# Transformer layers with mixing branches and seven-product block matmuls in feed-forward

A Trainium2 kernel in Tile, and a series of changes to it. Each change is traced through the code, then its result is given.

The kernel runs layers of feed-forward, mixing and feed-forward on 512 tokens of width 1024, multiplying on TensorE with each fp32 operand split into a high and a low part (`mm3`). Most gate and up columns are formed from 2×2 blocks with seven products: `sums` builds the input blocks in `st["r", i, j]`, and `BlockUnit` builds the weight blocks from streamed tiles and two `keep` tiles per depth slice. `gate_up` accumulates the products in shared PSUM banks `st["gb", ...]` and combines the partial sums in `st["c", i, j]`, where i is the token half and j is gate or up. `Queue` walks the jobs in order, fetching and splitting weights ahead of the matmuls. Tagged tile pools give the buffers, and tracked accesses to each tile supply the semaphores.

## The inputs

The reference program's inputs, by name, type and shape:

~~~text
x: float32 [1, 512, 1024]
mem: float32 [1, 256, 1024]
ffn1_pre_g: float32 [2, 1024]
ffn1_post_g: float32 [2, 1024]
ffn1_w_gate: float32 [2, 1024, 2816]
ffn1_w_up: float32 [2, 1024, 2816]
ffn1_w_down: float32 [2, 2816, 1024]
mix_pre_g: float32 [2, 1024]
mix_post_g: float32 [2, 1024]
w_in: float32 [2, 1024, 3592]
b_forget: float32 [2, 8]
mem_norm_g: float32 [1024]
w_mem_kv: float32 [2, 1024, 1024]
w_gate: float32 [2, 1024, 3072]
b_gate: float32 [2, 3072]
w_br_sb: float32 [2, 512, 1024]
w_br_fox: float32 [2, 512, 1024]
w_br_mem: float32 [2, 512, 1024]
w_out: float32 [2, 1024, 1024]
ffn2_pre_g: float32 [2, 1024]
ffn2_post_g: float32 [2, 1024]
ffn2_w_gate: float32 [2, 1024, 2816]
ffn2_w_up: float32 [2, 1024, 2816]
ffn2_w_down: float32 [2, 2816, 1024]
~~~

## The kernel

This version passes the check below. Parts that the changes do not touch are left out, as marked.

~~~python
import itertools
from contextlib import ExitStack, contextmanager
import concourse.bass as bass
import concourse.tile as tile
from concourse import mybir
from concourse.masks import make_identity
from concourse._compat import with_exitstack
F32 = mybir.dt.float32
F32R = mybir.dt.float32r
BF16 = mybir.dt.bfloat16
AF = mybir.ActivationFunctionType
ALU = mybir.AluOpType
AX = mybir.AxisListType
PSUM = bass.MemoryType.PSUM
P = 128
EPS = 1e-6
@with_exitstack
def kernel_body(
    ctx: ExitStack,
    tc: tile.TileContext,
    x: bass.AP,
    mem: bass.AP,
# ... lines 23 to 45 left out
):
    nc = tc.nc
    _, S, D = x.shape
    M = mem.shape[1]
    L = w_in.shape[0]
    NT = S // P
    ND = D // P
    MT = M // P
    HD = 64
    NP = 4
    NH = 8
    HEAD_ROWS = ((slice(0, HD), slice(HD, P), 0), (slice(HD, P), slice(0, HD), 1))
    NMH = 4
    NF = 22
    FC = 8
    NC = 2
    TRI = (0, 512, 896, 1152)
    TRIW = 1280
    QLO = (0, 128, 256, 256)
    cst = ctx.enter_context(tc.tile_pool(name="cst", bufs=1))
    sb = ctx.enter_context(tc.tile_pool(name="sb", bufs=1))
    ps = ctx.enter_context(tc.tile_pool(name="ps", bufs=1, space=PSUM))
    nc.scalar.preload_act_table_set("natural_log_exp_and_others")
    ident = cst.tile([P, P], F32, name="ident")
    make_identity(nc, ident)
    ident16 = ident[:].bitcast(BF16)[:, 1::2]
    eps_t = cst.tile([P, 1], F32, name="eps_t")
    nc.vector.memset(eps_t[:], D * EPS)
    one_t = cst.tile([P, 1], F32, name="one_t")
    nc.vector.memset(one_t[:], 1.0)
    causal16 = cst.tile([P, P], BF16, name="causal16")
    begins16 = cst.tile([P, S], BF16, name="begins16")
    sel = cst.tile([104, NH], F32, name="sel")
    def tmp(name):
        return sb.tile([P, S], F32, tag="f32t", bufs=5, name=name)
    BUFS = {"u": 2, "v": 6, "q": 2, "k": 2, "o": 8, "tri": 2, "raw": 4, "rs": 1, "cs": 1, "wh": 4, "wl": 4, "f": 4}
    def stile(shape, tag, name, dt=F32R):
        return sb.tile(shape, dt, tag=tag, bufs=BUFS[tag], name=name)
    def blk(tag, name):
        return stile([P, 2, S], tag, name)
    def pbank(tag, name):
        return ps.tile([P, S], F32, tag=tag, bufs=4, name=name)
    gain_srcs = (ffn1_pre_g, ffn1_post_g, mix_pre_g, mix_post_g, ffn2_pre_g, ffn2_post_g)
    memg = cst.tile([P, ND], F32, name="memg")
    nbgate = cst.tile([P, L, 3 * ND], F32, name="nbgate")
    bfor = cst.tile([NH, L], F32, name="bfor")
    nbfor = cst.tile([NH, L], F32, name="nbfor")
    def vectors():
        vecs, n = tmp("vecs"), L * 3 * ND
        nc.gpsimd.dma_start(vecs[0:ND, 0:P], mem_norm_g.rearrange("(d p) -> d p", p=P))
        nc.gpsimd.dma_start(vecs[0:n, P:2 * P], b_gate.rearrange("l (d p) -> (l d) p", p=P))
        yield 0.0
        pt = pbank("z", "vecs_t")
        nc.tensor.transpose(pt[:, 0:ND], vecs[0:ND, 0:P], ident[0:ND, 0:ND])
# ... lines 100 to 103 left out
    def gain_row(i, l, tag, name):
        t = stile([P, D], tag, name, F32)
        nc.sync.dma_start(t[:], gain_srcs[i][l:l + 1, :].broadcast_to([P, D]))
        return t
    def more_constants():
        later = tc.keep_in_program_order
        t0 = tmp("c0")
        later(nc.vector.memset(t0[:, :P], 0.0))
        nc.gpsimd.affine_select(out=t0[:, 256:256 + P], in_=t0[:, :P], pattern=[[-1, P]], compare_op=ALU.is_ge,
                                fill=-1e30, base=0, channel_multiplier=1)
        later(nc.vector.tensor_copy(causal16[:], t0[:, 256:256 + P]))
        t2, t3 = tmp("c2"), tmp("c3")
        later(nc.vector.memset(t2[:], 1.0))
        nc.gpsimd.affine_select(out=t3[:], in_=t2[:], pattern=[[-1, S]], compare_op=ALU.not_equal,
                                fill=0.0, base=S - P - 1, channel_multiplier=1)
        later(nc.vector.tensor_copy(begins16[:], t3[:]))
        t1 = tmp("c1")
        later(nc.vector.memset(t1[:104, :8], 0.0))
        for c in (0, 32, 64, 96):
            later(nc.vector.tensor_scalar(t1[c:c + 8, :8], ident[c:c + 8, c:c + 8], -1.0, None, ALU.mult))
        later(nc.vector.tensor_copy(sel[:], t1[:104, :8]))
        with nc.allow_non_contiguous_dma(reason="small vectors"):
# ... lines 126 to 128 left out
    def in_order(*engines):
# ... lines 130 to 135 left out
        for e in engines:
            prev = next((i for i in reversed(traced[:at]) if i.engine == e.engine), None)
            for i in traced[at:]:
                if i.engine == e.engine:
                    if prev is not None:
                        tc.add_manual_dep(i, prev.name, nosync, reason="in_order")
                    prev = i
    HALVES = (slice(0, S // 2), slice(S // 2, S))
    FULL = slice(0, S)
    def split(h_ap, l_ap, src, scale=None, later=False):
        if scale is None:
            both = [nc.scalar.copy(h_ap, src)]
            make = lambda: nc.vector.tensor_tensor(l_ap, src, h_ap.bitcast(F32), ALU.subtract)
        else:
            both = [nc.scalar.activation(h_ap, src, AF.Copy, scale=scale)]
            make = lambda: nc.vector.scalar_tensor_tensor(l_ap, src, scale, h_ap.bitcast(F32), ALU.mult, ALU.subtract)
        if later:
            return make
        both.append(make())
        if Q.pinned:
            for ins in both:
                tc.keep_in_program_order(ins)
    def log1p_exp(t, z, bias=0.0):
        nc.scalar.activation(t, z, AF.Exp, bias=bias)
        nc.vector.tensor_scalar(t, t, 2.0 ** 62, None, ALU.min)
        nc.scalar.activation(t, t, AF.Ln, bias=one_t[:t.shape[0]])
    def sigmoid_neg(t, z, bias):
        log1p_exp(t, z, bias=bias)
        nc.vector.scalar_tensor_tensor(t, z, bias, t, ALU.add, ALU.max)
        nc.scalar.activation(t, t, AF.Exp, scale=-1.0)
    def mm3(pt, lh, ll, rh, rl, start, stop, free=False):
        nc.tensor.matmul(pt, lh, rh, start=start, stop=False, skip_group_check=free)
        nc.tensor.matmul(pt, lh, rl, start=False, stop=False, skip_group_check=free)
        nc.tensor.matmul(pt, ll, rh, start=False, stop=stop, skip_group_check=free)
# ... lines 170 to 180 left out
    def quad_act(ts):
        return lambda k, c=FULL: (ts[k // 4][:, k % 4, 0, c], ts[k // 4][:, k % 4, 1, c])
    def list_act(ts):
        return lambda k, c=FULL: (ts[k][:, 0, c], ts[k][:, 1, c])
    PE_US = 1 / 2370.0
    class Unit:
        def __init__(self, src, k0, nk, c0, ncol, name, scale=None):
            self.tags, self.place = ("wh", "wl"), "raw"
            self.src, self.k0, self.nk, self.c0, self.ncol, self.name, self.scale = src, k0, nk, c0, ncol, name, scale
            self.h = self.raw = None
        def waits(self):
            return self.raw is None and self.h is None
        def ring(self):
            return self.place == "raw"
        def fetch(self):
            if not self.waits():
                return
            Q.fetched += self.ring()
            self.raw = stile([P, self.nk, self.ncol], self.place, "raw_" + self.name, F32)
            nc.sync.dma_start(self.raw[:], self.src[self.k0 * P:(self.k0 + self.nk) * P, self.c0:self.c0 + self.ncol]
                              .rearrange("(k p) c -> p k c", p=P))
        def load(self):
            if self.h is not None:
                return
            self.fetch()
            self.split_from(self.raw[:])
            self.loaded()
        def loaded(self):
            self.raw = None
            if self.ring():
                Q.fetched -= 1
            Q.fetch_ahead()
        def split_from(self, raw, **how):
            shape = [P, self.nk, self.ncol]
            if isinstance(self.tags, str):
                both = stile([P, 2] + shape[1:], self.tags, "w_" + self.name)
                self.h, self.l = both[:, 0], both[:, 1]
            else:
                self.h = stile(shape, self.tags[0], "wh_" + self.name)[:]
                self.l = stile(shape, self.tags[1], "wl_" + self.name)[:]
            return split(self.h, self.l, raw, scale=self.scale, **how)
    class BlockUnit(Unit):
        BLOCKS = ((0, 0), (1, 0), (0, 0), None, None, (0, 1), (1, 0))
        def __init__(self, n, src, rows, k0, nk, ncol, keep, name, pair=None):
            super().__init__(src, k0, nk, 0, ncol, name)
            self.n, self.rows, self.keep, self.fetched = n, rows, keep, False
            self.pair = pair
        def waits(self):
            return not self.fetched
        def ring(self):
            return self.BLOCKS[self.n] is not None
        def block(self, dst, b):
            r = (b[0] * self.rows + self.k0) * P
            src, c = (self.src, b[1] * self.ncol) if self.pair is None else (self.pair[b[1]], self.c0)
            return nc.sync.dma_start(dst, src[r:r + self.nk * P, c:c + self.ncol].rearrange("(k p) c -> p k c", p=P))
        def fetch(self):
            if self.fetched:
                return
            self.fetched = True
            if self.n == 2:
                tc.keep_in_program_order(self.block(self.keep.get(0, self.k0), (0, 1)))
            if self.n == 3:
                tc.keep_in_program_order(self.block(self.keep.get(1, self.k0), (1, 1)))
            if self.ring():
                Q.fetched += 1
                self.raw = stile([P, self.nk, self.ncol], "raw", "raw_" + self.name, F32)
                self.block(self.raw[:], self.BLOCKS[self.n])
        def load(self):
            if self.h is not None:
                return
            self.fetch()
            t = self.keep.get(0, self.k0) if self.n >= 2 else None
            b = self.keep.get(1, self.k0) if self.n >= 3 else None
            if self.n < 2:
                src = self.raw[:]
            elif self.n == 2:
                nc.vector.tensor_tensor(t, t, self.raw[:], ALU.subtract)
                src = t
            elif self.n == 3:
                nc.vector.tensor_tensor(t, b, t, ALU.subtract)
                src = t
            elif self.n == 4:
                src = b
            elif self.n == 5:
                nc.vector.tensor_tensor(b, b, self.raw[:], ALU.subtract)
                src = b
            else:
                ins = (t, self.raw[:]) if self.pair is None else (self.raw[:], t)
                nc.vector.tensor_tensor(t, *ins, ALU.subtract)
                src = t
            self.split_from(src)
            if self.ring():
                self.raw = None
                Q.fetched -= 1
            Q.fetch_ahead()
    class Keep:
        def __init__(self, make):
            self.make, self.got = make, {}
        def get(self, *key):
            if key not in self.got:
                self.got[key] = self.make(*key)
            return self.got[key]
    def wpair(src, ktiles, c0, name, scale=None):
        return [Unit(src, k, min(4, ktiles - k), c0, 256, f"{name}_{k}", scale) for k in range(0, ktiles, 4)]
    class Queue:
        AHEAD = 4
        def __init__(self):
            self.jobs, self.at, self.gen, self.hold = [], 0, None, False
            self.chains, self.t = [], 0.0
            self.fetched = 0
            self.pinned = False
            self.since = 0.0
        def add(self, units, run, ready=None):
            self.jobs.append((units, run, ready))
            return len(self.jobs)
        def step(self, limit):
            while True:
                if self.gen is None:
# ... lines 299 to 303 left out
                    for un in units:
                        un.load()
                    if not self.hold:
                        self.load_ahead()
# ... lines 308 to 314 left out
        def load_ahead(self, n=AHEAD):
            ahead, i = 0, self.at + 1
            while i < len(self.jobs) and ahead < n:
                for un in self.jobs[i][0]:
                    un.load()
                    ahead += 1
                i += 1
            self.hold = False
        def load_next(self, n):
            for units, _, _ in self.jobs[self.at + 1:]:
                for un in units:
                    if un.h is None:
                        if n == 0:
                            return
                        un.load()
                        n -= 1
        def fetch_ahead(self):
            for units, _, _ in self.jobs[self.at:]:
                for un in units:
                    if un.waits():
                        if un.ring() and self.fetched == BUFS["raw"]:
                            return
                        un.fetch()
        def until(self, n):
            while self.at < n and self.step(n) is not None:
                pass
        def past(self, n, us_, limit):
            self.until(n)
            while self.at == n and self.since < us_ and self.step(limit) is not None:
                pass
        def spawn(self, chain):
            self.chains.append([self.t, chain])
# ... lines 347 to 367 left out
    Q = Queue()
    hT = []
    hsave = nc.dram_tensor("hsave", (NT, P, D), F32, kind="Internal").ap()
    mn_saved = nc.dram_tensor("mn_saved", (2, P, ND, M), F32, kind="Internal").ap()
    HF = (slice(0, S), slice(S, D))
    FULL_D = slice(0, D)
    def new_h(name):
        hT[:] = [stile([P, D], "o", f"h{name}_{t}", F32) for t in range(NT)]
    assert D == 32 * 32
    RS = -16.0
# ... lines 378 to 392 left out
    class Sub:
        def __init__(self, name, g_post, g_pre, half, tag, slack=0.0):
            self.slack = slack
            self.name, self.g_post, self.g_pre, self.half, self.tag = name, g_post, g_pre, half, tag
            self.done, self.us = set(), []
        def ready(self, tiles):
            return lambda: self.done.issuperset(tiles)
        def begin(self):
            self.fs = [stile([P, D], "f", f"f{self.name}_{t}", F32) for t in range(NT)]
        def gains(self, quick=False):
# ... lines 403 to 416 left out
            self.sf, self.sh = ([sb.tile([P, 6], F32, tag="ns" + x, bufs=NT, name=f"n{x}{self.name}_{t}")
                                 for t in range(NT)] for x in "fh")
        def squared(self, src, st, a, junk):
            nc.scalar.activation(junk, src, AF.Square, accum_out=st[:, a:a + 1])
        def scaled(self, dst, src, hf):
            c = RS * (0.5 if self.half else 1.0)
            nc.vector.scalar_tensor_tensor(dst, src, c, self.gp[:, HF[hf]], ALU.mult, ALU.mult)
        def alloc(self):
            if not self.us:
                self.us = [stile([P, 4, 2, S], "u", f"us_{self.name}_{i}") for i in range(2)]
        def result(self, t, hf, src):
            sq = tmp(f"sq{self.name}_{t}_{hf}")
            self.squared(src, self.sf[t], hf, sq[:])
            self.scaled(self.fs[t][:, HF[hf]], src, hf)
        def last_part(self, t, hf, c, pt, i):
# ... lines 432 to 440 left out
            for hc in (HF[1 - hf], *(slice(HF[hf].start + p.start, HF[hf].start + p.stop) for p in HALVES)):
                nc.vector.scalar_tensor_tensor(h[:, hc], f[:, hc], r, h[:, hc], ALU.mult, ALU.add)
                nc.sync.dma_start(out[0, t * P:(t + 1) * P, hc], h[:, hc])
        def residual(self, t):
            r = rstd(self.sf[t], 0, 1)
            f, h = self.fs[t], hT[t]
            if self.g_pre is None:
                for c in HF:
                    nc.vector.scalar_tensor_tensor(h[:, c], f[:, c], r, h[:, c], ALU.mult, ALU.add)
                    nc.sync.dma_start(out[0, t * P:(t + 1) * P, c], h[:, c])
            else:
                nc.vector.scalar_tensor_tensor(h[:], f[:], r, h[:], ALU.mult, ALU.add)
                self.squared(h[:], self.sh[t], 0, f[:])
        def normed(self, t, parts=(FULL_D,)):
            r = rstd(self.sh[t], 0)
            for c in parts:
                nc.vector.scalar_tensor_tensor(self.fs[t][:, c], hT[t][:, c], r, self.gq[:, c], ALU.mult, ALU.mult)
        def turned(self, t):
            self.alloc()
            ts_ = slice(t * P, (t + 1) * P)
            for hf in range(2):
                pt = pbank("z", f"ut{self.name}_{t}_{hf}")
                for e in range(4):
                    d = 4 * hf + e
                    nc.tensor.transpose(pt[:, e * P:(e + 1) * P], self.fs[t][:, d * P:(d + 1) * P], ident[:])
                split(self.us[hf][:, :, 0, ts_], self.us[hf][:, :, 1, ts_],
                      pt[:].rearrange("p (e q) -> p e q", e=4), scale=RS)
            self.done.add(t)
        def chain(self, t):
            self.residual(t)
            if self.g_pre is not None:
                yield ("wait", W_H)
                self.normed(t)
                yield ("wait", W_U[t] + self.slack)
                self.turned(t)
                yield ("pe", 0.9)
    W_H, W_U = 4.8, (8.0, 7.0, 7.0, 5.7)
    TG = (0, 4, 8, 12)
    EARLY = NC * FC
    HR = ("o", "o", "o", "o", "o", "o", "tri", "tri")
    ORDER = (0, 2, 3, 4, 5, 1, 6)
    FIRST = (0, 1, 2, 3, 4, 5, 6)
    def ffn(l, src, wg, wu, wd, dst, name, spare, aside=None):
        hid, st = {}, {}
        hr = {}
        act = lambda k, c=FULL: quad_act(src.us)(k, c)
        def silu(f, pg):
            s = tmp(f"s{name}_{f}")
            nc.scalar.activation(s[:], pg[:], AF.Silu)
            return s
        def hidden(f, pg, pu):
            s = silu(f, pg) if pg is not None else st.pop(("silu", f))
            nc.vector.tensor_tensor(s[:], pu[:], s[:], ALU.mult)
            t = blk("q" if f < EARLY + 2 else "o", f"hid{name}_{f}")
            hid[f] = t[:, 0], t[:, 1]
            split(*hid[f], s[:])
            if f == NF - 1:
                tc.keep_in_program_order(nc.scalar.preload_act_table_set("natural_log_exp_and_others"))
        def pair(f):
            i = f // 2
            if i not in hr:
                hr[i] = stile([P, 2, S], HR[i], f"hr{name}_{i}", F32)
            return hr[i]
        def whole(i, j):
            t = st["r", i, j] = stile([P, 4, S // 2], "f", f"r{name}_{i}{j}", F32)
            nc.vector.tensor_tensor(t[:], src.us[j][:, :, 0, HALVES[i]].bitcast(F32),
                                    src.us[j][:, :, 1, HALVES[i]].bitcast(F32), ALU.add)
        def block_sum(n, to, a, b, op, tag):
            r = st["r", to // 10, to % 10][:]
            nc.vector.tensor_tensor(r, *(st["r", x // 10, x % 10][:] for x in (a, b)), op)
            st["a", n] = r, tag
        def parts_of(n):
            r, tag = st["a", n]
            t = stile([P, 2, 4, S // 2], tag, f"ag{name}_{n}")
            split(t[:, 0], t[:, 1], r)
            st["ag", n] = t
        def sums():
            whole(1, 0)
            whole(1, 1)
            block_sum(2, 11, 10, 11, ALU.add, "k")
            parts_of(2)
            yield
            whole(0, 0)
            block_sum(5, 10, 0, 10, ALU.subtract, "tri")
            block_sum(3, 0, 11, 0, ALU.subtract, "k")
            parts_of(3)
            yield
            whole(0, 1)
            block_sum(4, 1, 1, 0, ALU.subtract, "tri")
            parts_of(4)
            parts_of(5)
            yield
        def input_block(n, k, e):
            c = slice(e * P, (e + 1) * P)
            if n in (0, 1, 6):
                i = n // 6
                t, c = src.us[(0, 1, None, None, None, None, 1)[n]], slice(i * S // 2 + c.start, i * S // 2 + c.stop)
                return t[:, k, 0, c], t[:, k, 1, c]
            t = st["ag", n]
            return t[:, 0, k, c], t[:, 1, k, c]
        def seeds(tag, name, parts):
            banks = [pbank(tag, f"{name}_{e}") for e in range(len(parts))]
            for pt, part in zip(banks, parts):
                nc.scalar.copy(pt[:], part)
            return banks
        def gate_up(f, n, uns, last_of_top):
            seeded = ("gb", 1) in st if n == 1 else False
            if n in (0, 1, 2) and not seeded:
                st["gb", SUM[n]] = [pbank("mm", f"pt{name}_{f}_{n}_{e}") for e in range(2)]
            pts = st.pop(("gb", 1)) if n == 1 else st["gb", SUM[n]]
            opens, ends = n in (0, 1, 2), n in (1, 4, 6)
            for un in uns:
                for k in range(un.nk):
                    kk = un.k0 + k
                    for e in range(2):
                        mm3(pts[e][:], *input_block(n, kk, e), un.h[:, k], un.l[:, k], opens and kk == 0 and not seeded,
                            ends and kk == ND // 2 - 1, free=True)
                        yield 3 * S * PE_US
            i, j = TO[n]
            if n in (0, 2, 3, 6):
                st["c", i, j] = stile([P, 2, S], "f", f"c{name}_{f}_{i}{j}", F32)
            t = st["c", i, j]
            for e in range(2):
                if n == 6 or seeded:
                    nc.scalar.activation(t[:, e], pts[e][:], AF.Silu)
                elif n in (0, 2, 3):
                    nc.scalar.copy(t[:, e], pts[e][:])
                else:
                    nc.vector.tensor_tensor(t[:, e], t[:, e], pts[e][:], ALU.add)
            if n == 1 and not seeded:
                nc.scalar.activation(t[:], t[:], AF.Silu)
            if n == 4 and last_of_top == 1:
                st["gb", 1] = seeds("mm", f"pt{name}_{f}_1", [st["c", 0, 0][:, e] for e in range(2)])
            if n == 6 or n == last_of_top:
                u = st["c", i, 1]
                nc.vector.tensor_tensor(u[:], u[:], st["c", i, 0][:], ALU.mult)
                st["hid", f, i] = u
        def feature_major(f):
            for i in range(2):
                u = st.pop(("hid", f, i))
                for b in range(2):
                    f2 = f + 2 * b
                    pt = pbank("mm" if f == TG[-1] else "z", f"th{name}_{f2}_{i}")
                    for m in range(2):
                        for e in range(2):
                            nc.tensor.transpose(pt[:, (2 * m + e) * P:(2 * m + e + 1) * P],
                                                u[:, e, (2 * b + m) * P:(2 * b + m + 1) * P], ident[:])
                    yield 0.45
                    out_ = pt[:].rearrange("p (m q) -> p m q", m=2)
                    nc.scalar.copy(pair(f2)[:, :, HALVES[i]], out_)
        def group(f):
            order = FIRST if f == TG[0] else ORDER
            top = max((1, 4), key=order.index)
            keep = Keep(lambda i, k0: stile([P, 2, S], "v", f"kt{name}_{f}_{i}_{k0}", F32)[:])
            for n in order:
                uns = []
                for k in range(0, ND // 2, 2):
                    uns.append(BlockUnit(n, wg[l], ND // 2, k, 2, S, keep, f"t{name}_{f}_{n}_{k}", (wg[l], wu[l])))
                    uns[-1].c0 = f * P
                yield uns, (lambda n=n, uns=uns: gate_up(f, n, uns, top))
            yield [], lambda: feature_major(f)
        def park():
            if src.name != "x":
                for t in range(NT):
                    nc.sync.dma_start(hsave[t], hT[t][:])
        def halved(f, ug, uu, half):
            if half == 0:
                st["p"] = [pbank("mm", f"p{x}{name}_{f + m}") for x in "gu" for m in range(2)]
            else:
                Q.hold, Q.pinned = False, True
                Q.load_ahead()
                Q.pinned = False
                next(summed)
            c = HALVES[half]
            for uns, pts in ((ug, st["p"][:2]), (uu, st["p"][2:])):
                for low in (False, True):
                    for un in uns:
                        for k, (m, pt) in itertools.product(range(un.nk), enumerate(pts)):
                            kk, cols = un.k0 + k, slice(m * P, (m + 1) * P)
                            wh, wl = un.h[:, k, cols], un.l[:, k, cols]
                            ah, al = act(kk, c)
                            if low:
                                nc.tensor.matmul(pt[:, c], wh, al, start=False, stop=False, skip_group_check=True)
                                nc.tensor.matmul(pt[:, c], wl, ah, start=False, stop=kk == ND - 1, skip_group_check=True)
                            else:
                                nc.tensor.matmul(pt[:, c], wh, ah, start=kk == 0, stop=False, skip_group_check=True)
                            yield (1 + low) * S // 2 * PE_US
            if half == 1:
                for m in range(2):
                    hidden(f + m, st["p"][m], st["p"][2 + m])
        def gates(f, ug, ahead=False):
            st[f] = [pbank("mm", f"pg{name}_{f + m}") for m in range(2)]
            for m in range(2):
                yield from gemm(st[f][m][:], ug, m, act)
                if ahead:
                    st["silu", f + m], st[f][m] = silu(f + m, st[f][m]), None
        def ups(f, uu):
            for m in range(2):
                pu = pbank("mm", f"pu{name}_{f + m}")
                yield from gemm(pu[:], uu, m, act)
                hidden(f + m, st[f][m], pu)
        def down_out(t, hf, pt, seeded):
            if seeded:
                return pt
            f = dst.fs[t][:, HF[hf]]
            nc.vector.tensor_tensor(f, f, pt, ALU.add)
            return f
# ... lines 648 to 667 left out
        SUM = (0, 1, 2, 0, 2, 0, 0)
        TO = ((0, 0), (0, 0), (1, 1), (0, 1), (0, 1), (1, 1), (1, 0))
        def product(ci, n, uns):
            if n == 0 and ci == 0:
                dst.begin()
# ... lines 673 to 696 left out
        def products(ci):
            def make(i, k0):
                if k0 == 0:
                    st["bt", i] = stile([P, 2, 2, S], "k", f"bt{name}_{i}", F32)
                return st["bt", i][:, k0 // 2]
            keep, w = Keep(make), wd[l, ci * FC * P:(ci + 1) * FC * P]
            for n in ORDER:
                uns = [BlockUnit(n, w, FC // 2, k, 2, S, keep, f"d{name}_{ci}_{n}_{k}") for k in range(0, FC // 2, 2)]
                yield uns, (lambda n=n, uns=uns: product(ci, n, uns))
        marks, todo = {}, iter(())
        later = []
        def behind():
            for job in later:
                Q.add(*job)
            later.clear()
        def some(n):
            for one in itertools.islice(todo, n):
                Q.add(*one)
        def turns(f):
            *jobs, turn = group(f)
            later.append(turn)
            return iter(jobs)
        def downs(ci):
            Q.add([], lambda: iter(first_factor(ci, 0) or ()))
            return products(ci)
        ug, uu = (wpair(w[l], ND, EARLY * P, f"{x}{name}_{EARLY}") for x, w in (("g", wg), ("u", wu)))
        marks["early"] = ug + uu
        for un, place in zip(ug + uu, ("tri", "tri", (spare, spare), (spare, spare))):
            un.tags = place
        summed = sums()
        add_sums = lambda: Q.add([], lambda: iter(next(summed) or ()))
        Q.add(ug + uu, lambda: halved(EARLY, ug, uu, 0), src.ready((0, 1)))
        Q.add([], lambda: halved(EARLY, ug, uu, 1), src.ready(range(NT)))
        Q.add([], lambda: iter(park() or ()))
        marks["first"] = len(Q.jobs)
        pairs = [(wpair(wg[l], ND, f * P, f"g{name}_{f}"), wpair(wu[l], ND, f * P, f"u{name}_{f}")) for f in (18, 20)]
        add_sums()
        Q.add(pairs[0][0], lambda: gates(18, pairs[0][0], True))
        add_sums()
        todo = turns(TG[0])
        some(8)
        if name == "a0":
            Q.add([], vectors)
            Q.add([], lambda: iter(mem_stats() or ()))
        for g in TG[1:]:
            todo = turns(g)
            some(2)
            over, later[:] = later[1:], later[:1]
            behind()
            some(7)
            later[:] = over
        todo = downs(0)
        some(2)
        behind()
        some(1)
        Q.add(pairs[0][1], lambda: ups(18, pairs[0][1]))
        some(7)
        todo = downs(1)
        some(3)
        norm = aside() if aside is not None else None
        Q.add(pairs[1][0], lambda: gates(20, pairs[1][0]))
        some(4)
        if aside is not None:
            Q.add([], lambda: iter((next(norm),)))
        Q.add(pairs[1][1], lambda: ups(20, pairs[1][1]))
# ... lines 762 to 767 left out
        def reload():
            new_h(name)
            for t in range(NT):
                nc.sync.dma_start(hT[t][:], hsave[t] if src.name != "x" else x[0, t * P:(t + 1) * P, :])
        down(wd[l, f0 * P:], NF - f0, hact, down_out, f"d{name}", dst, marks, reload, carry=True)
        return marks
    def down(w, ktiles, act, emit, name, dst, marks, before=None, carry=False):
        PAIRS = ((0, 1), (2, 3))
        AFTER = {(0, 0): ((0, 1),), (0, 1): ((1, 1),), (1, 1): ((2, 1), (3, 1)), (2, 1): ((2, 0),), (2, 0): ((3, 0),)}
        banks = {}
        def seed(hf, ts):
            for t, b in AFTER.get((ts[0], hf), ()) if carry else ():
                parts = HALVES if halves(b, t) else (FULL,)
                banks[t, b] = [pbank("mm", f"p{name}_{b}_{t}_{i}") for i in range(len(parts))]
                for pt, c in zip(banks[t, b], parts):
                    nc.scalar.copy(pt[:, c], dst.fs[t][:, HF[b]][:, c])
        def halves(hf, t):
            return t == NT - 1 and dst.g_pre is None and hf == 0
        def tiles(uns, hf, ts, done=None):
            seeded = (ts[0], hf) in banks
            pts = [banks.pop((t, hf))[0] if seeded else pbank("mm", f"p{name}_{hf}_{t}") for t in ts]
            for un in uns:
# ... lines 790 to 799 left out
            for t, src in [(t, emit(t, hf, pt[:], seeded)) for t, pt in zip(ts, pts)]:
                dst.result(t, hf, src)
        def at_last(uns, hf, t):
            parts = [(c, pt) for c, pt in zip(HALVES, banks.pop((t, hf)))]
            for i, (c, pt) in enumerate(parts):
# ... lines 805 to 810 left out
                dst.last_part(t, hf, c, pt[:, c], i)
        def late(uns, hf, t):
            if halves(hf, t):
                yield from at_last(uns, hf, t)
# ... lines 815 to 821 left out
        uns = [[Unit(w, k, 2, hf * S, S, f"{name}_{i}_{k}") for k in range(0, ktiles, 2)] for i, hf in enumerate((0, 1, 0))]
        def first():
            for un in uns[1] + marks["next"][0]:
                un.load()
            if before is not None:
                before()
            dst.gains()
            yield from tiles(uns[0], 0, PAIRS[0])
        def second():
            again = iter(uns[2])
            yield from tiles(uns[1], 1, PAIRS[1], lambda: next(again).load())
# ... lines 833 to 840 left out
    mem_rstd = cst.tile([P, MT, 2], F32, name="mem_rstd")
    def mem_stats():
        for t in range(MT):
            raw, ss = stile([P, D], "v", f"mst{t}", F32), mem_rstd[:, t]
            nc.sync.dma_start(raw[:], mem[0, t * P:(t + 1) * P, :])
            nc.scalar.activation(raw[:], raw[:], AF.Square, accum_out=ss[:, 0:1])
            nc.vector.tensor_scalar(ss[:, 0:1], ss[:, 0:1], 1.0 / D, EPS, ALU.mult, ALU.add)
            nc.scalar.activation(ss[:, 1:2], ss[:, 0:1], AF.Ln)
            nc.scalar.activation(ss[:, 1:2], ss[:, 1:2], AF.Exp, scale=-0.5)
            nc.vector.tensor_scalar(ss[:, 0:1], ss[:, 0:1], ss[:, 1:2], None, ALU.mult)
            nc.vector.tensor_scalar(ss[:, 0:1], ss[:, 0:1], ss[:, 1:2], None, ALU.mult)
            nc.vector.tensor_scalar(ss[:, 0:1], ss[:, 0:1], -0.5, 1.5, ALU.mult, ALU.add)
            nc.vector.tensor_scalar(ss[:, 1:2], ss[:, 1:2], ss[:, 0:1], None, ALU.mult)
# ... lines 854 to 917 left out
    def vproj(un, act, t, pt):
        ts_ = slice(t * P, (t + 1) * P)
        for k in range(un.nk):
            kk = un.k0 + k
            ah, al = act(kk)
            mm3(pt[:, :un.ncol], ah[:, ts_], al[:, ts_], un.h[:, k], un.l[:, k], kk == 0, kk == ND - 1)
            yield 3 * un.ncol * PE_US
    def tri_tile(name):
        t = stile([P, 1 + 2 * TRIW // P, P], "tri", name)
        nc.gpsimd.memset(t[:, 0].bitcast(F32), 0.0)
        return t
    def tri_part(t, part, kt, lo=0):
        n = (1 + part) * TRIW // P if kt == NT - 1 else 1 + part * TRIW // P + TRI[kt] // P
        if lo:
            return t[:, 0:n + 1:n]
        return t[:, n:n + NT - kt]
    def attend(pv, j, value, tri, ot, name):
        r, rl, _ = HEAD_ROWS[j]
        for kt in range(NT):
# ... lines 937 to 945 left out
    def transposed(ptile, name):
        tri = tri_tile("pt" + name)
        for kt in range(NT):
            pt = pbank("z", f"pt{name}_{kt}")
            for i in range(kt, NT):
                nc.tensor.transpose(pt[:, i * P:(i + 1) * P], ptile[i][:, kt * P:(kt + 1) * P], ident[:])
            split(tri_part(tri, 0, kt), tri_part(tri, 1, kt), pt[:, kt * P:].rearrange("p (a b) -> p a b", b=P))
        return tri
    def stick_head(q, k, value, j, ot, name, late):
# ... lines 955 to 983 left out
        yield ("pe", 1.2)
    def fox_pre(q, k, j, hd, cs, name):
        r, ro, _ = HEAD_ROWS[j]
        rs_ = slice(ro.start, min(ro.stop, 104))
# ... lines 988 to 993 left out
    def fox_head(q, k, value, j, qk, ot, name, ahead):
        rc = slice(0, 104 if j == 0 else P)
        ptile, stats = {}, sb.tile([P, NT, 2], F32, tag="st", bufs=2, name="st" + name)
# ... lines 997 to 1022 left out
    def mem_head(q, ks, vs, hd, ot, name, begun):
        scale = P ** -0.5
        pts = []
        for i2 in range(NT // 2):
# ... lines 1027 to 1033 left out
            st = sb.tile([P, 4], F32, tag="st4", bufs=4, name=f"st{name}_{i2}")
# ... lines 1035 to 1067 left out
    W_MORE = {(0, 0): (-8.0, -1.5), (0, 1): (-0.7, -1.0), (1, 0): (0.8, 0.0), (1, 1): (0.5, -1.3),
# ... lines 1069 to 1071 left out
    W_K = 4.0
    FOX = (2, 3, 0, 1)
# ... lines 1074 to 1091 left out
    def mixing(l, src, ks, vs, values, dst):
        act = lambda k, c=FULL: quad_act(src.us)(k, c)
        st, marks = {}, {}
        def q_mem(c, un):
            for m in range(2):
                i = 2 * c + m
                pt = pbank("mm", f"pqm{l}_{i}")
                yield from gemm(pt[:], un, m, act)
                qm = blk("qk"[m], f"qm{l}_{i}")
                split(qm[:, 0], qm[:, 1], pt[:])
                st.setdefault("qm", []).append(qm)
        def v_gates(br, c, un):
            st["fl"] = sb.tile([P, NT, NH], F32, tag="fl", bufs=1, name=f"fl{l}")
# ... lines 1105 to 1133 left out
        def v_all(br, un):
            for t in range(NT):
                vt = stile([P, 4, 4, HD], "v", f"v{l}_{br}_{t}")
                st.setdefault(("v", br), []).append(vt)
                pt = pbank("mm", f"pv{l}_{br}_{t}")
                for un1 in un:
                    yield from vproj(un1, act, t, pt)
                split(vt[:, :, 0:4:3, :], vt[:, :, 1:3, :], pt[:].rearrange("p (a e c) -> p a e c", a=4, e=2))
        def proj(key, un, scale):
            nm = f"{key[0]}{l}_{key[1]}_{key[2]}"
            pt = pbank("mm", "p" + nm)
# ... lines 1145 to 1170 left out
        def project(br, p):
            base = br * 1536
            marks["before", br, p] = len(Q.jobs)
            for x, off, scale in (("q", 0, 0.125), ("k", 512, None)):
                un1 = Unit(w_in[l], 0, ND, base + off + p * P, P, f"{x}{l}_{br}_{p}")
                marks[br, p] = Q.add([un1], lambda x=x, un1=un1, scale=scale: proj((x, br, p), un1, scale))
                if (br, p, x) == (1, FOX[0], "q"):
                    Q.add([], lambda: forget_cumsum(l, st["fl"], st))
        def merge(br, w_br, dp, apart=False):
            ug = wpair(w_gate[l], ND, br * D + dp * 256, f"wg{l}_{br}_{dp}", scale=-1.0)
            ub = wpair(w_br[l], NP, dp * 256, f"wb{l}_{br}_{dp}")
            gate = {}
            def sigmoid(m):
                d = 2 * dp + m
                nm = f"{l}_{br}_{d}"
                pg = pbank("mm", "pg" + nm)
                yield from gemm(pg[:], ug, m, act)
                gate[m] = tmp("ga" + nm)
                sigmoid_neg(gate[m][:], pg[:], nbgate[:, l, br * ND + d:br * ND + d + 1])
# ... lines 1190 to 1238 left out
        def reload():
            dst.begin()
            new_h(f"m{l}")
            for i in range(NT):
                nc.sync.dma_start(hT[i][:], hsave[i])
# ... lines 1244 to 1250 left out
                def head(i):
                    Q.until(marks["qm", i // 2])
                    return mem_head(st["qm"][i], ks, vs, i, st["o", 2][i], f"m{l}_{i}",
                                    lambda: Q.until(marks["values"]))
                def part(g):
                    for kind, us_ in g:
                        yield (kind, us_)
                        if kind == "wait":
                            return
# ... lines 1260 to 1272 left out
            def stick(p, j):
                return stick_head(st["q", 0, p], st["k", 0, p], lambda kt: st["v", 0][kt][:, p], j, st["o", 0][p], f"s{l}_{p}_{j}",
                                  W_MORE.get((p, j), (0.0, 0.0)))
            def pre(at, j):
                if j == 2:
                    at, j = at + 1, 0
                p = FOX[at] if at < NP else None
                if (p, j) not in fx and ("k", 1, p) in st:
                    fx[p, j] = fox_pre(st["q", 1, p], st["k", 1, p], j, 2 * p + j, st["cs"], f"{l}_{p}_{j}")
            def fox(at, j):
                pre(at, j)
                p = FOX[at]
                return fox_head(st["q", 1, p], st["k", 1, p],
                                lambda kt: st["v", 1, p // 2][kt // 2][:, 2 * (kt % 2) + p % 2], j, fx[p, j], st["o", 1][p],
                                f"f{l}_{p}_{j}", lambda: pre(at, j + 1))
# ... lines 1288 to 1304 left out
    LAYERS = range(L)
# ... lines 1306 to 1311 left out
    def warm(n):
        for _ in range(n):
            tc.keep_in_program_order(nc.tensor.matmul(wps[:], wsb[:, 0:P], wsb[:, 0:S], start=True, stop=True))
    def begin():
# ... lines 1316 to 1342 left out
        def stats(t):
            sub.squared(hT[t][:], sub.sh[t], 0, sub.fs[t][:])
            return rstd(sub.sh[t], 0)
        def scaled(t, hf, r):
            nc.vector.scalar_tensor_tensor(sub.fs[t][:, HF[hf]], hT[t][:, HF[hf]], r, sub.spread[hf][:], ALU.mult, ALU.mult)
# ... lines 1348 to 1379 left out
        for t, us_ in ((2, 6.5), (3, 3.2)):
            yield ("wait", us_)
            sub.turned(t)
            yield ("pe", 0.9)
    def boundary(before, must, limit):
        Q.until(before["late"])
        Q.weave(None, limit, must)
# ... lines 1387 to 1409 left out
_INS = ['x', 'mem', 'ffn1_pre_g', 'ffn1_post_g', 'ffn1_w_gate', 'ffn1_w_up', 'ffn1_w_down',
# ... lines 1411 to 1413 left out
def kernel(**inputs):
# ... lines 1415 to 1419 left out
    for name in _INS:
        a = _np.ascontiguousarray(inputs[name])
        arrays[f"in_{name}_dram"] = a
        args.append(nc.dram_tensor(f"in_{name}_dram", a.shape, mybir.dt.from_np(a.dtype), kind="ExternalInput").ap())
    args.append(nc.dram_tensor("out_0_dram", (1, 512, 1024), F32, kind="ExternalOutput").ap())
# ... lines 1425 to 1429 left out
~~~

## The check

Each version is built for the chip and then run in the instruction-level simulator with its race detector on. The run must end, and the outputs must be finite and agree with the reference within bounds. A version can fail by a data race (a PSUM bank conflict among them), a semaphore race, a deadlock, NaN or inf, wrong values, a read of memory that it has not written, or a refusal by the build. The simulator fills memory that was never written with NaN and refuses most reads of bytes that still belong to an earlier tile. Tile gives a tile its slot at its first write; tiles of one tag take their slots in the order in which the code first writes them, while other ready work may be reordered; a deadlock over slots is found when the kernel is built.

## Change 1, to the kernel above

~~~diff
--- before.py
+++ after.py
@@ -517,7 +517,7 @@
         def sums():
             whole(1, 0)
             whole(1, 1)
-            block_sum(2, 11, 10, 11, ALU.add, "k")
+            block_sum(2, 11, 11, 10, ALU.subtract, "k")
             parts_of(2)
             yield
             whole(0, 0)
~~~

The change makes `sums` form input block 2 as `r` 11 minus `r` 10, where it was their sum. Two things are to be checked: whether the new block 2 matches the weight difference that `BlockUnit` builds for `n == 2`, and whether blocks 3 and 4, derived from `r` 11 by later `block_sum` calls, still give the combinations their products need.

`whole(i, j)` puts Aij (token half i, depth half j) into `st["r", i, j]`. For `n == 2`, `fetch` brings block `(0, 1)` to the `keep` tile and `BLOCKS[2]`, `(0, 0)`, to `self.raw`; `load` subtracts them, so T1 = B01−B00. The later weights are T2 = B11−T1 for 3, T3 = B11−B01 for 5 and B10−T2 for 6. Beside the unchanged T1, block 2 is now A11−A10.

Block 3 is `r` 11 minus `r` 0, so A11−A10−A00. Block 4 is A01−A11+A10+A00, and block 5 stays A00−A10. The up columns of token half 1 collect products 2, 0, 3 and 5, in which A10 meets −T1−T2−T3 = B01−2·B11 where B01 is needed. The gate columns there collect 0, 3, 5 and 6, in which A10 meets −T2−T3 = −B00+2·B01−2·B11 where B00 is needed.

In token half 0 the A10 terms −T2−T1+B11 cancel, so blocks 3 and 4 do no harm there. The hidden values of rows 256 to 511 are wrong, and the output rows built from them are wrong too.

Verdict: it gives wrong values.

Result: the version gave wrong values.

~~~text
output 0 (1, 512, 1024): relative error 7.605e-01 (under 2e-2 is asked for); farthest at (0, 398, 475): -3.211406946182251 for 7.828845977783203
~~~

## Change 2, to the kernel above

~~~diff
--- before.py
+++ after.py
@@ -512,7 +512,7 @@
         def parts_of(n):
             r, tag = st["a", n]
             t = stile([P, 2, 4, S // 2], tag, f"ag{name}_{n}")
-            split(t[:, 0], t[:, 1], r)
+            split(t[:, 0], t[:, 1], r, scale=-1.0 if n == 3 else None)
             st["ag", n] = t
         def sums():
             whole(1, 0)
~~~

The change has `parts_of` split input block 3 with a scale of -1.0, while the other blocks are split unscaled. Two things are to be checked: whether product 3 enters the banks `st["gb", SUM[3]]` with the sign that the `n == 3` weights of `BlockUnit` require, and whether `split` with this scale leaves high and low parts that together equal the negated block.

`r` 11 holds A10+A11 (token half, then depth half), and `block_sum(3, 0, 11, 0, ALU.subtract, "k")` makes `r` 0 equal S2 = A10+A11−A00. For `n == 3`, `BlockUnit.load` computes `b` minus `t`, which is T2 = B11−B01+B00. `SUM[3]` is 0, so the matmuls add product 3 onto A00·B00 in `st["gb", 0]`, and no later line subtracts it. The up columns of token half 0 add products 0, 3, 2 and 4, and block 4 is A01−S2. With +S2 the factor of A00 is B00−T2+B11 = B01. With −S2 it is B00+T2+B11 = 2·B00+2·B11−B01.

`split` with a scale writes h as a copy of −1.0·src on ScalarE and l as src·(−1.0) minus h on VectorE. The two parts therefore equal −S2 together. `r` itself is not written, so block 4 still reads +S2.

The split is faithful, and the negated product stands alone. Products 5 and 6 accumulate on the same banks, so `st["c", 1, 1]` and `st["c", 1, 0]` also carry −2·S2·T2. Both token halves get wrong hidden values.

Verdict: it gives wrong values.

Result: the version gave wrong values.

~~~text
output 0 (1, 512, 1024): relative error 1.098e+00 (under 2e-2 is asked for); farthest at (0, 43, 351): 4.202341556549072 for -5.884744167327881
~~~

## Change 3, to the kernel above

~~~diff
--- before.py
+++ after.py
@@ -526,7 +526,7 @@
             parts_of(3)
             yield
             whole(0, 1)
-            block_sum(4, 1, 1, 0, ALU.subtract, "tri")
+            block_sum(4, 1, 0, 1, ALU.subtract, "tri")
             parts_of(4)
             parts_of(5)
             yield
~~~

The change swaps the operands of the subtraction that forms input block 4, so `sums` computes `r` 0 minus `r` 1. Two things are to be checked: whether product 4 enters the banks `st["gb", SUM[4]]` with the sign that the `n == 4` weights of `BlockUnit` require, and whether `block_sum` may write `st["r", 0, 1]` in place when that tile is the second operand.

After block 3, `r` 0 holds S2 = A10+A11−A00 (token half, then depth half), and `whole(0, 1)` puts A01 in `r` 1. Block 4 is now S2−A01. For `n == 4`, `BlockUnit.load` takes `src = b`, the plain block `(1, 1)`, B11. `SUM[4]` is 2, so product 4 accumulates on S1·T1 in `st["gb", 2]`, with S1 = A10+A11 and T1 = B01−B00, and `ALU.add` adds that bank to `st["c", 0, 1]`. A01 enters the up columns through product 4 alone, so they get −A01·B11 where +A01·B11 is needed. A00 gets B00−T2−B11 = B01−2·B11, with T2 = B11−T1, and A10 gets T1+T2+B11 = 2·B11 where 0 is needed.

In `block_sum` the output is `st["r", 0, 1]`, and the second operand is the same tile with the same access pattern. VectorE forms each output element from the inputs at its own index, so the in-place write stores S2−A01 exactly.

`st["c", 1, 1]` copies the bank at `n == 2`, before product 4 arrives. The damage is the up values of tokens 0 to 255, which then multiply the gate.

Verdict: it gives wrong values.

Result: the version gave wrong values.

~~~text
output 0 (1, 512, 1024): relative error 7.581e-01 (under 2e-2 is asked for); farthest at (0, 215, 694): 6.475566387176514 for -3.688992977142334
~~~
